# A change to a kernel

A Trainium2 kernel in raw Bass. Each change is traced through the code before it is run; then its result is given, and at the end why.

## The inputs

From the reference program:

~~~python
D_MODEL = 1024
BATCH = 1
SEQ = 512
DEPTH = 1
POOL_WINDOWS = (2, 4, 8, 16)
N_POOL_GROUPS = len(POOL_WINDOWS)
POOL_WIDTH = D_MODEL
POOL_GROUP = POOL_WIDTH // N_POOL_GROUPS
HEAD_DIM = 64
N_Q_HEADS = D_MODEL // HEAD_DIM
N_KV_HEADS = 2
GQA_GROUP = N_Q_HEADS // N_KV_HEADS
WINDOW = 128
BLOCK = 128
ROPE_DIM = HEAD_DIM // 4
ROPE_THETA = 500000.0
Q_WIDTH = N_Q_HEADS * HEAD_DIM
KV_WIDTH = N_KV_HEADS * HEAD_DIM
D_FF = 2816
CONV_WIDTH = 3
EPS = 1e-6
IN_WIDTH = POOL_WIDTH + Q_WIDTH + 2 * KV_WIDTH + 2 * D_MODEL
N_META = 16
GRID_W = 64
DN_HEADS = 4
DN_HEAD_DIM = 128
DN_WIDTH = DN_HEADS * DN_HEAD_DIM
DN_CHUNK = 64
CONV_W = 5
AT_Q_HEADS = 8
AT_KV_HEADS = 2
AT_HEAD_DIM = 64
AT_WIDTH = AT_Q_HEADS * AT_HEAD_DIM
AT_KV_WIDTH = AT_KV_HEADS * AT_HEAD_DIM
Q_BLOCK = 128
ROPE_THETA_2 = 10000.0
ROPE_AXIS_DIM = AT_HEAD_DIM // 2
D_FF_2 = 4 * D_MODEL
MIX_WIDTH = DN_WIDTH + AT_WIDTH
IN_COLS = 4 * DN_WIDTH + 4 * DN_HEADS + AT_WIDTH + 2 * AT_KV_WIDTH
def setup_inputs(seed=0):
    out = dict(first_inputs(seed))
    for name, value in second_inputs(seed + 1).items():
        if name != "x":
            out[name + "_2"] = value
    return out
def setup_inputs(seed=0):
    import zlib
    import numpy as np
    out = dict(_drawn_inputs(seed))
    spreads = {}
    factors = {'q_norm': 8.0,
     'k_norm': 8.0,
     'sinks': 53.69,
     'conv_b': 3.098,
     'dn_out_norm_2': 11.736,
     'q_norm_2': 24.29,
     'k_norm_2': 24.654,
     'norm_mix_pre_2': 2.869,
     'norm_mix_post_2': 4.116,
     'norm_mlp_pre_2': 15.132,
     'norm_mlp_post_2': 57.929}
    for name, (base, spread) in spreads.items():
        noise = np.random.default_rng([zlib.crc32(name.encode()), seed]).standard_normal(out[name].shape)
        drawn = base * np.exp(spread * noise) if base else spread * noise
        out[name] = __import__('jax').numpy.asarray(drawn.astype(out[name].dtype))
    for name, factor in factors.items():
        out[name] = (out[name] * factor).astype(out[name].dtype)
    return out
~~~

## The kernel

This version passes the check below. Parts that the changes do not touch are left out, as marked.

~~~python
from contextlib import ExitStack
import concourse.bass as bass
import numpy as np
from concourse import mybir
P = 128
F32 = mybir.dt.float32
F32R = mybir.dt.float32r
I32 = mybir.dt.int32
ALU = mybir.AluOpType
ACT = mybir.ActivationFunctionType
AX = mybir.AxisListType.X
T = 512
META = 16
L = META + T
HALF = L // 2
D = 1024
KT = D // P
# ... lines 18 to 33 left out
U_DN2 = U_AT2 + 6
# ... lines 35 to 106 left out
def wait(eng, sem, value):
    if isinstance(value, int) and value <= 0:
        return
    eng.wait_ge(sem, value)
# ... lines 111 to 129 left out
def build(nc, w_stream, w_ba, x_t, vec, cst, cst1, cst2, pos, out):
    ctx = ExitStack()
    with ctx:
# ... lines 133 to 136 left out
        ps = ctx.enter_context(nc.psum_tensor("ps", [P, 8, 512], F32))
        raw = [sb(f"raw{i}", [P, 8, P]) for i in range(2)]
        w_hi = [sb(f"w_hi{i}", [P, 8, P], F32R) for i in range(4)]
        w_lo = [sb(f"w_lo{i}", [P, 8, P], F32R) for i in range(4)]
        xT = sb("xT", [P, KT, L])
        h_hi = sb("h_hi", [P, KT, L], F32R)
        h_lo = sb("h_lo", [P, KT, L], F32R)
# ... lines 144 to 200 left out
        DQ, DK, DV = ar(4, L), ar(4, L), ar(4, L)
        DZ = ar(4, T)
        AQ = ar(4, T)
        OD = ar(4, T)
# ... lines 205 to 211 left out
        x5 = ar(2, L + 4)
        y5, e5, r5, i5 = ar(L), ar(L), ar(L), ar(L)
        s5 = OD[:, 0:2, :].rearrange("p a b -> p (a b)")[:, 0:L]
# ... lines 215 to 227 left out
        split_done = [sem(f"split_done{i}") for i in range(4)]
        unit_done = [sem(f"unit_done{i}") for i in range(4)]
# ... lines 230 to 238 left out
        S = {n: sem(n) for n in names}
# ... lines 240 to 243 left out
        def rounds(u, i=0):
            return u // 4 + i + 1
        def product(eng, u, i=0):
            eng.wait_ge(unit_done[u % 4], rounds(u, i))
# ... lines 248 to 255 left out
        REAL = slice(META, L)
        halves = [slice(0, HALF), slice(HALF, L)]
        block = ctx.enter_context(nc.Block())
        @block.sync
        def _(sp):
            for k in range(0, KT, 4):
                sp.dma_start(xT[:, k:k + 4, :], x_t[:, k:k + 4, :]).then_inc(S["x_loaded"], 16)
            sp.dma_start(V[:], vec).then_inc(S["v_loaded"], 16)
            def load(i):
                for j in range(4):
                    if j >= 2:
                        sp.wait_ge(split_done[j - 2], i + 1)
                    elif not isinstance(i, int) or i > 0:
                        sp.wait_ge(split_done[j + 2], i)
# ... lines 270 to 284 left out
            for f in range(KT):
                sp.wait_ge(S["x_ready"], 24 + f + 1)
                sp.dma_start(out[:, f, :], xT[:, f, REAL]).then_inc(S["out_done"], 16)
            sp.wait_ge(S["out_done"], 16 * KT)
        @block.gpsimd
        def _(pool):
            def split(i):
                for j in range(4):
                    pool.wait_ge(raw_ready[j % 2], 16 * (2 * i + j // 2 + 1))
                    if not isinstance(i, int) or i > 0:
                        pool.wait_ge(unit_done[j], i)
                    pool.nop(nofuse=True)
                    pool.wait_ge(S["ones_ready"], 1)
                    pool.tensor_scalar(w_hi[j][:], raw[j % 2][:], 1.0, 1.0, ALU.mult, ALU.mult).then_inc(S["pool_step"], 1)
                    pool.wait_ge(S["pool_step"], 4 * i + j + 1)
                    pool.tensor_tensor(w_lo[j][:], raw[j % 2][:], w_hi[j][:], ALU.subtract).then_inc(split_done[j], 1)
# ... lines 301 to 314 left out
        def _(act):
            step = Steps(act, S["act_step"])
            def a(o, i, f, **kw):
                return nc.scalar.activation(o, i, f, **kw)
            def square(n, f, src, cols):
                wait(act, S["sq_used"], 8 * n + f - 1)
                a(n_sq[:, f % 2, 0:cols], src, ACT.Square).then_inc(S["sq_ready"], 1)
            def root(n, src, dst):
                act.wait_ge(S["sq_used"], 8 * (n + 1))
                a(dst, src, ACT.Sqrt, scale=1.0 / D, bias=cst_ap("eps", 1)).then_inc(S["rs_ready"], 1)
            def high(n, cols):
                for f in range(KT):
                    act.wait_ge(S["hn_ready"], 8 * n + f + 1)
                    a(h_hi[:, f, cols], n_h[:, f % 2, 0:cols.stop - cols.start], ACT.Copy).then_inc(S["hi_ready"], 1)
            act.wait_ge(S["c_loaded"], 16)
            act.wait_ge(S["x_loaded"], 32)
            for f in range(KT):
# ... lines 332 to 340 left out
            def qk_in(t, n, u, gain):
                product(act, u)
                wait(act, S["qk_side"], t - 1)
                wait(act, S["qk_dve"], t - 1)
                if t == 0:
                    act.wait_ge(S["rope_ready"], 4)
                a(sqb[:, t % 2, :], ps[:, n % 2, :], ACT.Square)
# ... lines 348 to 369 left out
            def gate(i):
# ... lines 371 to 377 left out
                else:
                    wait(act, S["gp_done"], i - 9)
# ... lines 380 to 384 left out
            def exps(n):
                s = sm[n % 2] if n >= 4 else sm[n % 2][:, :, P:2 * P]
                act.wait_ge(S["mx_ready"], n + 1)
                b = 16 * (n % 2)
                for m in range(4):
                    a(s[:, m, :], s[:, m, :], ACT.Exp, bias=small[:, b + m:b + m + 1], accum_out=small[:, b + 8 + m:b + 9 + m])
                a(small[:, b + 12:b + 16], small[:, b + 4:b + 8], ACT.Exp).then_inc(S["exp_ready"], 1)
            def turned(n):
                act.wait_ge(S["pT_ready"], n + 1)
                wait(act, S["pv_done"], n)
# ... lines 395 to 407 stand in the diff
                square(1, f, xT[:, f, REAL], T)
            root(1, ps[:, 7, :], n_rs[:, 0:T])
            high(2, REAL)
            def up(i):
                for h in range(2):
                    j = 2 * i + h
                    for e, dst in ((0, cg), (1, cv)):
                        q = 2 * h + e
                        product(act, U_UP + q, i)
                        if isinstance(i, int):
                            wait(act, S["m1_ready"], j - 1)
                        else:
                            act.wait_ge(S["m1_ready"], 2 * i + (h - 1))
                        a(dst[:, h, :], ps[:, q, :], ACT.Identity, scale=V[:, ds(j + VOFF["conv_w"] + 2 * 2 * FT + e * FT)],
# ... lines 422 to 425 left out
            def m_high(src, n0, cnt):
                def body(i):
                    for j in range(4):
                        k = 4 * i + j
                        if isinstance(i, int):
                            wait(act, unit_done[(us + j) % 4], ring_before(us, j, i))
                        else:
                            act.wait_ge(unit_done[(us + j) % 4], ring_before(us, j, i))
                        a(g_hi[:, j, :], src[:, ds(k), :].rearrange("p a b -> p (a b)"), ACT.Copy).then_inc(S["ms_hi"], 1)
# ... lines 435 to 441 left out
            for j in range(2):
                act.wait_ge(unit_done[(us + j) % 4], ring_before(us, j, 5))
                a(g_hi[:, j, :], M1[:, 20 + j, :], ACT.Copy).then_inc(S["ms_hi"], 1)
            for f in range(KT):
# ... lines 446 to 451 left out
            def two(t, n=0):
                return ps[:, 2 * (t % 2):2 * (t % 2) + 2, 0:HALF]
            def flat(x):
                return x.rearrange("p (a b) -> p a b", a=2)
            def k2_in(t, n, u, gain):
                product(act, u)
                wait(act, S["k2_side"], t)
                wait(act, S["k2_dve"], t)
                a(flat(s5), two(n), ACT.Square)
                a(flat(e5), two(n), ACT.Copy, scale=gain).then_inc(S["t2_read"], 1)
# ... lines 462 to 466 left out
            a(flat(x5[:, 1, 0:L]), two(1), ACT.Copy).then_inc(S["t2_read"], 1)
# ... lines 468 to 490 left out
            def exp2(n):
                act.wait_ge(S["mx2_ready"], n + 1)
                a(flat(pp[n % 2][:, 0:L]), ps[:, 4:6, 0:HALF], ACT.Exp, bias=small2[:, n % 2:n % 2 + 1],
                  accum_out=small2[:, 2 + n % 2:3 + n % 2]).then_inc(S["e2_ready"], 1)
            def turned2(n):
                act.wait_ge(S["pT2_ready"], n + 1)
# ... lines 497 to 532 stand in the diff
                        b, L0, L2 = lane[d], 4 * d, 4 * d + 2
                        r = slice(0, META if st < 0 else P)
                        w = META if st < 0 else P
                        if name == "E":
                            act.wait_ge(dn_v[d], dve_at(st, "D"))
                            if st >= 0:
                                a(b["QE"], ps[:, L0, :].rearrange("p (a b) -> p a b", b=P), ACT.Exp)
# ... lines 540 to 546 left out
            for h in range(4):
                act.wait_ge(dn_v[0], dve_at(NB - 1, "O"))
                act.wait_ge(dn_v[1], dve_at(NB - 1, "O"))
                wait(act, S["on_ss"], h - 1)
                a(n_sq[:, h % 2, 0:T], OD[:, h, :], ACT.Square).then_inc(S["on_sq"], 1)
                act.wait_ge(S["on_ss"], h + 1)
                wait(act, S["hn_ready"], 32 + h)
                a(n_rs[:, 0:T], ps[:, h % 2, :], ACT.Sqrt, scale=1.0 / P, bias=cst_ap("eps", 1)).then_inc(S["on_rs"], 1)
                act.wait_ge(S["hn_ready"], 32 + h + 1)
                a(h_hi[:, h, REAL], n_h[:, h % 2, 0:T], ACT.Copy).then_inc(S["hi_ready"], 1)
            for f in range(4, KT):
                act.wait_ge(S["hn_ready"], 32 + f + 1)
                a(h_hi[:, f, REAL], n_h[:, f % 2, 0:T], ACT.Copy).then_inc(S["hi_ready"], 1)
            mixb = F2
            for f in range(KT):
# ... lines 562 to 567 left out
            for f in range(KT):
# ... lines 569 to 572 left out
            def up2(i):
                for q in range(4):
                    product(act, U_UP2 + q, i)
                    if isinstance(i, int):
                        wait(act, S["m2_ready"], 4 * i + q - 3)
# ... lines 578 to 584 left out
            act.wait_ge(unit_done[(U_DOWN2 + 31) % 4], rounds(U_DOWN2 + 31))
            for f in range(KT):
# ... lines 587 to 590 left out
        def _(pe):
            mm = nc.tensor.matmul
            def unit(u, i, work):
                pe.wait_ge(split_done[u % 4], rounds(u, i))
                last = work(w_hi[u % 4], w_lo[u % 4])
                last.then_inc(unit_done[u % 4], 1)
            def tile(u, i, dst, pieces=(REAL,)):
                def work(hi, lo):
                    for k in range(KT):
                        for n, (w, h) in enumerate(((hi, h_hi), (hi, h_lo), (lo, h_hi))):
                            for p, cols in enumerate(pieces):
                                last = mm(dst[p], w[:, k, :], h[:, k, cols], start=(k == 0 and n == 0),
                                          stop=(k == KT - 1 and n == 2))
                    return last
                unit(u, i, work)
            def squares(n, f, dst, cols):
                pe.wait_ge(S["sq_ready"], 8 * n + f + 1)
                for p, c in enumerate(cols):
                    last = mm(dst[p], ones[:], n_sq[:, f % 2, c], start=(f == 0), stop=(f == KT - 1))
# ... lines 610 to 612 left out
            for f in range(KT):
                squares(0, f, [ps[:, 7, :]], ALL)
            pe.wait_ge(S["h_ready"], 8)
            for f in range(8):
                wait(pe, S["tile_read"], f - 1)
                tile(U_POOLIN + f, 0, [ps[:, f % 2, :]])
            def qk_side(t):
                pe.wait_ge(S["tile_read"], (9 if t == 0 else t + 10))
                wait(pe, S["qk_sqrt"], t - 1)
                wait(pe, S["qk_dve"], t - 1)
                mm(ps[:, 2 + t % 2, :], cst_ap("blk64"), sqb[:, t % 2, :], start=True, stop=True)
                mm(ps[:, 4 + t % 2, :], rot1, qgb[:, t % 2, :], start=True, stop=True).then_inc(S["qk_side"], 1)
# ... lines 625 to 630 left out
            for t in range(1, 9):
                pe.wait_ge(S["tile_read"], t + 8)
                tile(U_Q + t - 1, 0, [ps[:, (9 + t) % 2, :]])
                if t == 1:
                    pe.wait_ge(S["qk_dve"], 1)
                    mm(ps[:, 6, :], cst_ap("swap"), KA, start=True, stop=True).then_inc(S["kb_done"], 1)
# ... lines 637 to 644 left out
            def pooled(k):
                pe.wait_ge(S["win_ready"], 2 * k + 2)
                pe.wait_ge(S["pg_ready"], 2 * k + 2)
                def work(hi, lo):
                    for g in range(2):
                        for f in range(2):
                            for kk in range(2):
                                for n, (w, h) in enumerate(((hi, g_hi), (hi, g_lo), (lo, g_hi))):
                                    last = mm(ps[:, 2 + 2 * g + f, :], w[:, 4 * g + 2 * f + kk, :], h[:, 2 * g + kk, :],
# ... lines 654 to 668 left out
            def scores(n):
                blk, g, par = n // 4, n // 2 % 2, n % 2
                wait(pe, S["s_read"], n)
                K = KA if g == par else KB
                r = slice(64 * par, 64 * par + 64)
                c = slice((blk - 1) * P, (blk + 1) * P) if blk else slice(0, P)
                for m in range(4):
                    o = 256 * (m % 2) + (0 if blk else P)
                    last = mm(ps[:, 2 + m // 2, o:256 * (m % 2) + 256], Q[r, 4 * g + m, blk * P:(blk + 1) * P], K[r, c],
                              start=True, stop=True)
                last.then_inc(S["s_ready"], 1)
            def turn(n):
                blk = n // 4
                pe.wait_ge(S["p_ready"], n + 1)
                wait(pe, S["pT_copied"], n)
                for kb in range(0 if blk else 1, 2):
                    for m in range(4):
                        last = nc.tensor.transpose(ps[:, 4 + kb, m * P:(m + 1) * P], sm[n % 2][:, m, kb * P:(kb + 1) * P],
                                                   cst_ap("ident"))
                last.then_inc(S["pT_ready"], 1)
            def values(n):
                blk, g, par = n // 4, n // 2 % 2, n % 2
                pe.wait_ge(S["pT_copied"], n + 1)
                wait(pe, S["o_read"], n // 2 - 1)
                kbs = range(0 if blk else 1, 2)
                for kb in kbs:
# ... lines 695 to 710 stand in the diff
                if f < 2:
                    pe.wait_ge(S["tile_read"], 34)
                else:
                    pe.wait_ge(S["x_ready"], f - 1)
                tile(U_OUT + f, 0, [ps[:, f % 2, :]])
                if f:
# ... lines 717 to 719 left out
            def up(i):
                for q in range(4):
                    if isinstance(i, int):
                        wait(pe, S["up_read"], 4 * i + q - 3)
# ... lines 724 to 729 left out
            def down(us, n0, i, j, start, stop):
                pe.wait_ge(S["ms_ready"], n0 + 4 * i + j + 1)
                def work(hi, lo):
                    for f in range(KT):
                        for n, (w, h) in enumerate(((hi, g_hi), (hi, g_lo), (lo, g_hi))):
                            last = mm(ps[:, f, :], w[:, f, :], h[:, j, :], start=(start and n == 0), stop=(stop and n == 2),
# ... lines 736 to 747 left out
            for f in range(KT):
                squares(2, f, [ps[:, 0, 0:HALF], ps[:, 1, 0:HALF]], halves)
            pe.wait_ge(S["rs_ready"], 3)
            pe.wait_ge(S["h_ready"], 32)
            def two(t):
                return [ps[:, 2 * (t % 2), 0:HALF], ps[:, 2 * (t % 2) + 1, 0:HALF]]
            def wide(n, u):
                wait(pe, S["t2_read"], n - 1)
                tile(u, 0, two(n), halves)
            def k2_side(t):
                pe.wait_ge(S["t2_read"], 1 if t == 0 else t + 2)
                wait(pe, S["k2_sqrt"], t)
                wait(pe, S["k2_dve"], t)
# ... lines 761 to 763 left out
                for c in range(2):
                    mm(ps[:, 4 + c, 0:HALF], cst_ap("blk64"), s5[:, halves[c]], start=True, stop=True)
                for c in range(2):
                    last = mm(ps[:, 6 + c, 0:HALF], cst_ap("rot2"), e5[:, halves[c]], start=True, stop=True)
                last.then_inc(S["k2_side"], 1)
            wide(0, U_AT2)
            wide(1, U_AT2 + 1)
            k2_side(0)
            wide(2, U_AT2 + 2)
            pe.wait_ge(S["k2_dve"], 1)
            pe.wait_ge(S["k2_sqrt"], 1)
            for c in range(2):
                last = mm(ps[:, 4 + c, 0:HALF], cst_ap("swap"), AKA[:, halves[c]], start=True, stop=True)
            last.then_inc(S["kb2_done"], 1)
            pe.wait_ge(S["t2_read"], 2)
            for b in range(5):
                c0 = META + P * b if b < 4 else 0
                last = nc.tensor.transpose(ps[:, 6 + b // 4, (b % 4) * P:(b % 4) * P + P], x5[:, 1, c0:c0 + P], cst_ap("ident"))
            last.then_inc(S["v2_turned"], 1)
            for t in range(1, 5):
                k2_side(t)
                if t < 4:
                    wide(2 + t, U_AT2 + 2 + t)
            pe.wait_ge(S["k2_dve"], 5)
            pe.wait_ge(S["ba_split"], 2)
            for b in range(5):
                c0 = META + P * b if b < 4 else 0
                for k in range(KT):
                    for n, (h, w) in enumerate(((h_hi, wba_hi), (h_hi, wba_lo), (h_lo, wba_hi))):
                        last = mm(ps[:, 7, 16 * b:16 * b + 16], h[:, k, c0:c0 + P], w[:, k, :],
                                  start=(k == 0 and n == 0), stop=(k == KT - 1 and n == 2))
            last.then_inc(S["ba_done"], 1)
            pe.wait_ge(S["ba_ready"], 3)
            for b in range(5):
                r = slice(0, P if b < 4 else META)
                for d in range(2):
                    mm(ps[:, 6, 8 * b + 4 * d:8 * b + 4 * d + 4], cst_ap("upto_b" if d and b < 4 else "upto_f")[r, :],
                       G[r, b, 4 * d:4 * d + 4], start=True, stop=True)
                last = mm(ps[:, 6, 40 + 8 * b:48 + 8 * b], ones[r, :], G[r, b, :], start=True, stop=True)
# ... lines 803 to 805 left out
            def scores2(n):
                blk, h = n // 8, n % 8
                g, par = h // 4, h % 2
                wait(pe, S["e2_ready"], n)
                K = AKA if g == par else AKB
                r = slice(64 * par, 64 * par + 64)
                for c in range(2):
                    last = mm(ps[:, 4 + c, 0:HALF], AQ[r, h // 2, blk * P:(blk + 1) * P], K[r, halves[c]], start=True, stop=True)
                last.then_inc(S["s2_ready"], 1)
            def turn2(n):
                pe.wait_ge(S["p2_ready"], n + 1)
                wait(pe, S["pT2_copied"], n)
                for b in range(5):
                    c0 = META + P * b if b < 4 else 0
                    last = nc.tensor.transpose(ps[:, 6 + b // 4, (b % 4) * P:(b % 4) * P + P],
                                               pp[n % 2][:, c0:c0 + P], cst_ap("ident"))
                last.then_inc(S["pT2_ready"], 1)
            def values2(n):
                h = n % 8
                g, par = h // 4, h % 2
                pe.wait_ge(S["pT2_copied"], n + 1)
                wait(pe, S["o2_read"], n // 2)
                o = ps[64 * par:64 * par + 64, 7, 256:256 + P]
                for b in range(5):
                    r = slice(0, P if b < 4 else META)
                    last = mm(o, avtok[r, b, 64 * g:64 * g + 64], ppT[r, b, :], start=(b == 0), stop=(b == 4))
                last.then_inc(S["o2_done"], 1)
            def dn_sum(d):
                pe.wait_ge(S["dn_sq"], d + 1)
# ... lines 835 to 853 stand in the diff
                w = META if meta else P
                r = slice(0, w)
                for name in PE_M if meta else PE_R:
                    for d in range(2):
                        b = lane[d]
                        L0, L1, L2, L3 = (ps[:, 4 * d + n, :] for n in range(4))
                        blk = 4 if meta else (3 - st if d else st)
                        c0 = 0 if meta else META + P * blk
# ... lines 862 to 866 left out
                        if name == "A":
                            wait(pe, dn_v[d], dve_at(st - 1, "O") if st > 0 else (dve_at(-1, "O") if st == 0 else 0))
                            for h in range(4):
                                gb = G[r, blk, 4 * d + h:4 * d + h + 1].to_broadcast([w, w])
                                bb = BETA[r, blk, 4 * d + h:4 * d + h + 1].to_broadcast([w, w])
                                mm(hd(L0, h) if meta else L0[:, h * P:(h + 1) * P], gb, U_[r, r], start=True, stop=True)
                                mm(hd(L1, h), bb, cst_ap("ident")[r, r], start=True, stop=True)
                                mm(hd(L2, h), DK[:, h, cols], DK[:, h, cols], start=True, stop=True)
                                last = mm(hd(L3, h), DK[:, h, cols], DQ[:, h, cols], start=True, stop=True)
                        elif name == "T":
                            pe.wait_ge(dn_v[d], dve_at(st, "E"))
                            for h in range(4):
                                if meta:
                                    last = mm(hd(L2, h), b["X"][r, h, r], cst_ap("ident")[r, r], start=True, stop=True)
                                else:
                                    last = nc.tensor.transpose(hd(L2, h), b["X"][:, h, :], cst_ap("ident"))
                        elif name[0] == "P":
# ... lines 884 to 888 left out
                            for h in range(4):
                                last = mm(hd(L0, h), b["EM"][r, h, r], b["X"][r, h, r], start=True, stop=True)
                        elif name[:2] == "XY":
# ... lines 892 to 894 left out
                            for h in range(4):
                                if not final:
                                    mm(hd(L1, h), b["Y"][r, h, r], b["P"][r, h, r], start=True, stop=True)
                                last = mm(hd(L2, h), b["P"][r, h, r], b["Y"][r, h, r], start=True, stop=True)
                        elif name == "KV":
                            pe.wait_ge(dn_v[d], dve_at(st, "XY3" if meta else "XY6"))
                            kc = slice(c0, c0 + P)
                            for h in range(4):
                                nc.tensor.transpose(L0[:, h * P:(h + 1) * P], DK[:, h, kc], cst_ap("ident"))
                                last = nc.tensor.transpose(L3[:, h * P:(h + 1) * P], DV[:, h, kc], cst_ap("ident"))
                        elif name == "KS":
                            for h in range(4):
                                last = mm(L1[:, h * P:(h + 1) * P], DK[:, h, cols], ST[d][:, h, :], start=True, stop=True)
                        elif name == "VN":
                            pe.wait_ge(dn_v[d], dve_at(st, "KV" if meta else "R"))
                            R = b["X"] if meta else b["P"]
                            for h in range(4):
                                last = mm(L2[r, h * P:(h + 1) * P], b["Y"][r, h, r], R[r, h, :], start=True, stop=True)
                        elif name == "OS":
                            pe.wait_ge(dn_a[d], act_at(st, "VN"))
                            for h in range(4):
                                hc = slice(h * P, (h + 1) * P)
                                if not meta:
                                    mm(L3[:, hc], ST[d][:, h, :], b["QE"][:, h, :], start=True, stop=False)
                                    mm(L3[:, hc], b["EM"][:, h, :], b["QD"][:, h, :], start=False, stop=True)
                                last = mm(L0[:, hc], b["AT"][r, h, :], b["EM"][r, h, :], start=True, stop=True)
                        last.then_inc(dn_pe[d], 1)
            for h in range(4):
                pe.wait_ge(S["on_sq"], h + 1)
                wait(pe, S["on_rs"], h - 1)
                mm(ps[:, h % 2, :], ones[:], n_sq[:, h % 2, 0:T], start=True, stop=True).then_inc(S["on_ss"], 1)
            pe.wait_ge(S["h_ready"], 40)
            pe.wait_ge(S["on_rs"], 4)
            for f in range(KT):
                wait(pe, S["sq_ready"], 24 + f - 1 if f > 1 else 0)
# ... lines 930 to 934 left out
            for f in range(KT):
                squares(4, f, [ps[:, 7, :]], ALL)
            pe.wait_ge(S["h_ready"], 48)
            def up2(i):
                for q in range(4):
                    if isinstance(i, int):
                        wait(pe, S["relu_ready"], 4 * i + q - 3)
# ... lines 942 to 949 left out
            for f in range(KT):
                squares(5, f, [ps[:, 0, :]], ALL)
        @block.vector
        def _(dve):
# ... lines 954 to 959 left out
            def parts(n, cols, normal):
                w = cols.stop - cols.start
                def low(f):
                    dve.wait_ge(S["hi_ready"], 8 * n + f + 1)
                    v.tensor_tensor(h_lo[:, f, cols], n_h[:, f % 2, 0:w], h_hi[:, f, cols], ALU.subtract).then_inc(S["h_ready"], 1)
                for f in range(KT):
# ... lines 966 to 970 left out
                low(KT - 1)
            def gained(name, cols):
                w = cols.stop - cols.start
                def normal(f, dst):
                    v.scalar_tensor_tensor(out=dst, in0=xT[:, f, cols], scalar=vcol(name, f), in1=n_ri[:, 0:w],
# ... lines 976 to 978 left out
            v.memset(U[:, :, 0:META], 0.0)
            dve.wait_ge(S["v_loaded"], 16)
            for name, n, c in (("q_norm", 1, 0.125), ("q_norm2", 1, 0.125), ("b_gate", 16, 0.5), ("pool_scale", 8, 0.5),
                               ("dn_norm", 1, 0.5)):
# ... lines 983 to 992 left out
            step(v.tensor_scalar(ab, ab, big, None, ALU.add))
# ... lines 994 to 996 left out
            src = ang
            for c, dst in ((6.28125, nrd), (0.0019340515136718750, ang), (1.2556659146e-06, nrd)):
                step(v.scalar_tensor_tensor(out=dst, in0=ab, scalar=-c, in1=src, op0=ALU.mult, op1=ALU.add))
                step.settle()
                src = dst
# ... lines 1002 to 1008 left out
            def windows(g):
                u2 = U[:, 2 * g:2 * g + 2, :]
                dve.wait_ge(S["tile_read"], 2 * g + 2)
                wait(dve, S["win_ready"], g)
                src, d = u2, 1
                for n in range(g + 1):
                    dst = (W0, W1)[n % 2]
                    lo = 2 * d - 1
                    step(v.tensor_tensor(dst[:, :, lo:L], src[:, :, lo:L], src[:, :, lo - d:L - d], ALU.add))
                    step.settle()
                    src, d = dst, 2 * d
                other = W1 if src is W0 else W0
                cnt = cnt16[:, 16 * g:16 * g + 16].unsqueeze(1).to_broadcast([P, 2, 16])
                step(v.tensor_tensor(other[:, :, 0:16], src[:, :, META:META + 16], cnt, ALU.mult))
                step.settle()
                step(v.tensor_tensor(u2[:, :, META:META + 16], other[:, :, 0:16], u2[:, :, META:META + 16], ALU.subtract))
                v.scalar_tensor_tensor(out=u2[:, :, META + 16:L], in0=src[:, :, META + 16:L], scalar=1.0 / d,
                                       in1=u2[:, :, META + 16:L], op0=ALU.mult, op1=ALU.subtract).then_inc(S["win_ready"], 1)
# ... lines 1027 to 1035 left out
            def qk(t):
# ... lines 1037 to 1040 left out
                wait(dve, S["qk_dve"], t)
# ... lines 1042 to 1045 left out
                step(v.tensor_tensor(t1, t1, t2, ALU.add))
# ... lines 1047 to 1067 left out
            def masked_max(n):
                b = 16 * (n % 2)
                lo = 0 if n >= 4 else P
                s = sm[n % 2][:, :, lo:256]
                dve.wait_ge(S["s_ready"], n + 1)
                wait(dve, S["pT_ready"], n - 1)
                m = band[:, lo:256].unsqueeze(1).to_broadcast([P, 4, 256 - lo])
                v.tensor_tensor(s, ps[:, 2:4, :].rearrange("p a (b c) -> p (a b) c", c=256)[:, :, lo:256], m, ALU.add
                                ).then_inc(S["s_read"], 1)
                dve.wait_ge(S["s_read"], n + 1)
                step(v.tensor_reduce(small[:, b + 8:b + 12], s, AX, ALU.max))
                step.settle()
                hs = V[:, VOFF["sinks"] + 4 * (n % 4):VOFF["sinks"] + 4 * (n % 4) + 4]
                step(v.tensor_tensor(small[:, b + 8:b + 12], small[:, b + 8:b + 12], hs, ALU.max))
                step.settle()
                step(v.tensor_scalar(small[:, b:b + 4], small[:, b + 8:b + 12], -1.0, None, ALU.mult))
                step.settle()
                v.tensor_tensor(small[:, b + 4:b + 8], small[:, b:b + 4], hs, ALU.add).then_inc(S["mx_ready"], 1)
            def normalise(n):
                b = 16 * (n % 2)
                lo = 0 if n >= 4 else P
                s = sm[n % 2][:, :, lo:256]
                dve.wait_ge(S["exp_ready"], n + 1)
                den = small[:, b + 8:b + 12]
                step(v.tensor_tensor(den, den, small[:, b + 12:b + 16], ALU.add))
                step.settle()
                step(v.reciprocal(den, den))
                step.settle()
                v.tensor_tensor(s, s, den.unsqueeze(2).to_broadcast([P, 4, 256 - lo]), ALU.mult).then_inc(S["p_ready"], 1)
            def gate_pool(i):
                dve.wait_ge(S["tile_read"], 26 + i + 1)
                dve.wait_ge(S["pm_read"], 8)
                v.scalar_tensor_tensor(out=U[:, i, REAL], in0=tg[:, i % 2, :], scalar=1.0, in1=U[:, i, REAL],
                                       op0=ALU.add, op1=ALU.mult).then_inc(S["gp_done"], 1)
            def attn_out(n):
                blk, g = n // 4, n // 2 % 2
# ... lines 1104 to 1119 stand in the diff
                    dve.wait_ge(S["o_read"], 8)
                    dve.wait_ge(S["tile_read"], 34)
                step(v.scalar_tensor_tensor(out=GA[:, f, :], in0=GA[:, f, :], scalar=1.0, in1=Q[:, f, :], op0=ALU.add, op1=ALU.mult))
                step.settle()
                v.scalar_tensor_tensor(out=dst, in0=GA[:, f, :], scalar=0.5, in1=U[:, f, REAL], op0=ALU.mult, op1=ALU.add
                                       ).then_inc(S["hn_ready"], 1)
            parts(1, REAL, mixed)
            for f in range(KT):
                product(dve, U_OUT + f)
                v.tensor_tensor(xT[:, f, REAL], xT[:, f, REAL], ps[:, f % 2, :], ALU.add).then_inc(S["x_ready"], 1)
            inverse_root(1, T)
            parts(2, REAL, gained("ffn_norm", REAL))
            def up(i):
                for h in range(2):
                    j = 2 * i + h
                    for e, dst in ((0, cg), (1, cv)):
# ... lines 1136 to 1138 left out
                        v.scalar_tensor_tensor(out=dst[:, h, 1:T], in0=ps[:, q, 0:T - 1], scalar=V[:, ds(j + (w + 2 * FT))],
                                               in1=dst[:, h, 1:T], op0=ALU.mult, op1=ALU.add).then_inc(S["dve_up"], 1)
                        dve.wait_ge(S["dve_up"], 4 * i + q + 1)
                        v.scalar_tensor_tensor(out=dst[:, h, 2:T], in0=ps[:, q, 0:T - 2], scalar=V[:, ds(j + w)],
                                               in1=dst[:, h, 2:T], op0=ALU.mult, op1=ALU.add).then_inc(S["up_read"], 1)
# ... lines 1144 to 1148 left out
            def m_low(src, n0, j, i):
                dve.wait_ge(S["ms_hi"], n0 + 4 * i + j + 1)
                v.tensor_tensor(g_lo[:, j, :], src[:, ds(4 * i + j), :].rearrange("p a b -> p (a b)"), g_hi[:, j, :],
                                ALU.subtract).then_inc(S["ms_ready"], 1)
            def low4(src, n0):
                def body(i):
                    for j in range(4):
                        m_low(src, n0, j, i)
# ... lines 1157 to 1162 left out
            for f in range(KT):
                v.tensor_tensor(xT[:, f, REAL], xT[:, f, REAL], ps[:, f, :], ALU.add).then_inc(S["x_ready"], 1)
# ... lines 1165 to 1171 left out
            for t in range(5):
# ... lines 1173 to 1175 left out
                wait(dve, S["k2_dve"], t)
                step(v.reciprocal(i5, r5))
                step(v.tensor_tensor(y5, e5, c2, ALU.mult))
                step(v.tensor_tensor(flat(x5[:, 0, 0:L]), ps[:, 6:8, 0:HALF], flat(s2), ALU.mult))
                step.settle()
                step(v.tensor_tensor(y5, y5, x5[:, 0, 0:L], ALU.add))
                step.settle()
                if t == 0:
                    v.tensor_tensor(AKA, y5, i5, ALU.mult).then_inc(S["k2_dve"], 1)
                else:
                    v.tensor_tensor(AQ[:, t - 1, :], y5[:, REAL], i5[:, REAL], ALU.mult).then_inc(S["k2_dve"], 1)
            v.memset(x5[:, :, 0:2], 0.0)
            v.memset(x5[:, :, L + 2:L + 4], 0.0).then_inc(S["pads_ready"], 1)
# ... lines 1189 to 1192 left out
            step(v.tensor_tensor(tb[1], a_ps, row("dt_bias"), ALU.add))
# ... lines 1194 to 1198 left out
            v.tensor_scalar(tb[3], tb[2], 1.0, None, ALU.add).then_inc(S["ba_ready"], 1)
# ... lines 1200 to 1209 left out
            step(v.tensor_tensor(GCC, GCC, tb[1], ALU.add))
            step.settle()
            dve.wait_ge(S["tab_ready"], 2)
            step(v.tensor_tensor(GCC, GCC, NBE, ALU.add))
# ... lines 1214 to 1216 left out
            step(v.tensor_scalar(BETA, tb[0], 0.5, 0.5, ALU.mult, ALU.add))
# ... lines 1218 to 1226 left out
            def max2(n):
                dve.wait_ge(S["s2_ready"], n + 1)
                v.tensor_reduce(small2[:, n % 2:n % 2 + 1], ps[:, 4:6, 0:HALF], mybir.AxisListType.XY, ALU.max, negate=True
                                ).then_inc(S["mx2_ready"], 1)
            def norm2(n):
                rs2 = small2[:, 2 + n % 2:3 + n % 2]
                dve.wait_ge(S["e2_ready"], n + 1)
                step(v.reciprocal(rs2, rs2))
                step.settle()
                v.tensor_scalar(pp[n % 2][:, 0:L], pp[n % 2][:, 0:L], rs2, None, ALU.mult).then_inc(S["p2_ready"], 1)
            def out2(n):
                if n % 2:
# ... lines 1239 to 1254 stand in the diff
                    ins = v.scalar_tensor_tensor(out=y5, in0=x5[:, d % 2, j:j + L], scalar=vcol("dconv", 12 * j + d), in1=y5,
                                                 op0=ALU.mult, op1=ALU.add)
                    if n < 3:
                        step(ins)
# ... lines 1259 to 1281 stand in the diff
                r = slice(0, w)
                for name in DVE_M if meta else DVE_R:
                    for d in range(2):
                        b = lane[d]
                        L0, L1, L2, L3 = (ps[:, 4 * d + n, :].rearrange("p (a b) -> p a b", b=P) for n in range(4))
                        if meta:
# ... lines 1288 to 1291 left out
                        c0 = META + P * blk
# ... lines 1293 to 1305 left out
                        elif name == "E":
                            dve.wait_ge(dn_a[d], act_at(st, "E"))
                            step(v.tensor_tensor(EM, EM, U_, ALU.mult))
                            if not meta:
                                step(v.tensor_tensor(b["QE"], b["QE"], DQ[:, :, c0:c0 + P], ALU.mult))
# ... lines 1311 to 1339 left out
                        elif name == "R":
# ... lines 1341 to 1344 left out
                            last = v.tensor_tensor(b["P"], b["P"], b["X"], ALU.add)
                        elif name == "O":
# ... lines 1347 to 1349 left out
                            else:
# ... lines 1351 to 1353 left out
                                else:
                                    step(v.tensor_tensor(o, o, L3, ALU.add))
# ... lines 1356 to 1358 left out
                                last = v.tensor_tensor(ST[d], ST[d], L0, ALU.add)
                        last.then_inc(dn_v[d], 1)
            def heads(f, dst):
                if f < 4:
                    dve.wait_ge(S["on_rs"], f + 1)
                    wait(dve, S["hn_ready"], 32 + f)
                    step(v.reciprocal(n_ri[:, 0:T], n_rs[:, 0:T]))
                    step.settle()
                    step(v.scalar_tensor_tensor(out=OD[:, f, :], in0=OD[:, f, :], scalar=vcol("dn_norm"), in1=n_ri[:, 0:T],
                                                op0=ALU.mult, op1=ALU.mult))
                    step.settle()
                    v.tensor_tensor(dst, OD[:, f, :], DZ[:, f, :], ALU.mult).then_inc(S["hn_ready"], 1)
                else:
                    v.tensor_copy(dst, AQ[:, f - 4, :]).then_inc(S["hn_ready"], 1)
            parts(4, REAL, heads)
            mixb = F2
            def add_normed(src, name, f):
                step(v.scalar_tensor_tensor(out=src[:, f, :], in0=src[:, f, :], scalar=vcol(name, f), in1=n_ri[:, 0:T],
                                            op0=ALU.mult, op1=ALU.mult))
                step.settle()
                v.tensor_tensor(xT[:, f, REAL], xT[:, f, REAL], src[:, f, :], ALU.add).then_inc(S["x_ready"], 1)
            inverse_root(3, T)
            for f in range(KT):
# ... lines 1382 to 1393 left out
            for f in range(KT):
# ... lines 1395 to 1400 left out
def kernel(**inputs):
    import concourse.bacc as _bacc
    from concourse.bass_utils import run_bass_kernel_spmd as _run
    I = {k: np.asarray(v) for k, v in inputs.items()}
# ... lines 1405 to 1413 left out
    w_ba = np.ascontiguousarray(w_in2[:, 2048:2064].reshape(KT, P, 16).transpose(1, 0, 2).reshape(P, KT * 16))
    x = np.concatenate([I["meta_tokens_2"], I["x"][0]])
    x_t = np.ascontiguousarray(x.T.reshape(KT, P, L).transpose(1, 0, 2))
# ... lines 1417 to 1437 left out
~~~

## The check

Each version is built for the chip and then run in the instruction-level simulator with its race detector on. The run must end, and the outputs must be finite and agree with the reference within bounds. A version can fail by a data race, a semaphore race, a deadlock, NaN or inf, wrong values, a read of memory that it has not written, or a refusal by the build. The simulator fills memory that was never written with NaN and refuses most reads of bytes that still belong to an earlier tile.

## Change 1, to the kernel above

~~~diff
--- before.py
+++ after.py
@@ -395,13 +395,13 @@
                 if n >= 4:
                     a(pT[:, 0, :], ps[:, 4, :], ACT.Copy)
                 a(pT[:, 1, :], ps[:, 5, :], ACT.Copy).then_inc(S["pT_copied"], 1)
+            exps(0)
+            exps(1)
             for n in range(16):
-                exps(n)
-                if n:
-                    turned(n - 1)
+                turned(n)
                 if n < 14:
+                    exps(n + 2)
                     gate(n + 2)
-            turned(15)
             high(1, REAL)
             for f in range(KT):
                 act.wait_ge(S["x_ready"], f + 1)
@@ -497,36 +497,46 @@
                 wait(act, S["o2_done"], n)
                 a(ppT[:, 0:4, :].rearrange("p a b -> p (a b)"), ps[:, 6, :], ACT.Copy)
                 a(ppT[:, 4, :], ps[:, 7, 0:P], ACT.Copy).then_inc(S["pT2_copied"], 1)
-            def dn_in(d):
+            def dn_copy(d):
                 product(act, U_DN2 + d)
-                wait(act, S["dn_ready"], d - 1)
+                wait(act, S["dn_c"], d - 1)
                 a(flat(x5[:, d % 2, 2:L + 2]), two(d), ACT.Copy).then_inc(S["t2_read"], 1)
                 if d < 12:
-                    wait(act, S["dn_ready"], d)
+                    wait(act, S["dn_c"], d)
                     act.wait_ge(S["t2_read"], 6 + d + 1)
                     a(y5, x5[:, d % 2, 2:L + 2], ACT.Copy, scale=vcol("dconv", 24 + d)).then_inc(S["c_act"], 1)
+            def dn_tanh(d):
+                wait(act, S["dn_c"], d)
+                if d < 12:
                     act.wait_ge(S["dn_dve"], d + 1)
                     a(e5, y5, ACT.Tanh, scale=0.5).then_inc(S["c_act"], 1)
                 else:
-                    wait(act, S["dn_ready"], d)
                     act.wait_ge(S["t2_read"], 6 + d + 1)
                     a(e5[:, 0:T], x5[:, d % 2, 2 + META:2 + L], ACT.Tanh, scale=0.5).then_inc(S["c_act"], 1)
-            def dn_norm(d):
+            def dn_square(d):
                 act.wait_ge(S["dn_c"], d + 1)
-                src = (DQ if d < 4 else DK)[:, d % 4, :]
-                a(s5, src, ACT.Square).then_inc(S["dn_sq"], 1)
+                a(s5, (DQ if d < 4 else DK)[:, d % 4, :], ACT.Square).then_inc(S["dn_sq"], 1)
+            def dn_root(d):
                 act.wait_ge(S["dn_ss"], d + 1)
+                wait(act, S["dn_ready"], d)
                 q = d < 4
                 a(flat(r5), two(d), ACT.Sqrt, scale=float(P) if q else 1.0, bias=cst_ap("eps512" if q else "eps4", 1)
                   ).then_inc(S["dn_sqrt"], 1)
-            for d in range(16):
-                dn_in(d)
-                exp2(2 * d)
-                turned2(2 * d)
-                if d < 8:
-                    dn_norm(d)
-                exp2(2 * d + 1)
-                turned2(2 * d + 1)
+            exp2(0)
+            exp2(1)
+            for n in range(32):
+                d = n // 2
+                turned2(n)
+                if n < 30:
+                    exp2(n + 2)
+                if n % 2 == 0:
+                    if 1 <= d <= 8:
+                        dn_root(d - 1)
+                    dn_copy(d)
+                else:
+                    dn_tanh(d)
+                    if d < 8:
+                        dn_square(d)
             for st in range(-1, NB):
                 for i, name in enumerate(ACT_M if st < 0 else ACT_R):
                     for d in range(2):
@@ -695,16 +705,15 @@
                     last = mm(ps[64 * par:64 * par + 64, 6 + n // 2 % 2, :], vtok[:, blk - 1 + kb, 64 * g:64 * g + 64],
                               pT[:, kb, :], start=(kb == kbs[0]), stop=(kb == 1))
                 last.then_inc(S["pv_done"], 1)
+            scores(0)
+            scores(1)
             for n in range(16):
-                scores(n)
-                if n:
-                    turn(n - 1)
+                turn(n)
+                if n < 14:
+                    scores(n + 2)
+                values(n)
                 if n < 14:
                     gate(n + 2)
-                if n:
-                    values(n - 1)
-            turn(15)
-            values(15)
             pe.wait_ge(S["h_ready"], 16)
             pe.wait_ge(S["o_read"], 8)
             for f in range(KT):
@@ -835,19 +844,36 @@
                 for c in range(2):
                     last = mm(two(d)[c], ones[:], s5[:, halves[c]], start=True, stop=True)
                 last.then_inc(S["dn_ss"], 1)
-            for d in range(16):
-                if d >= 2:
-                    wait(pe, S["dn_sqrt"], min(d - 1, 8))
-                wide(6 + d, U_DN2 + d)
-                scores2(2 * d)
-                turn2(2 * d)
-                values2(2 * d)
-                if d < 8:
+            def wide_half(d, part):
+                u = U_DN2 + d
+                if part == 0:
+                    wait(pe, S["t2_read"], 6 + d - 1)
+                    if d >= 2:
+                        wait(pe, S["dn_sqrt"], min(d - 1, 8))
+                    pe.wait_ge(split_done[u % 4], rounds(u))
+                for k in range(4 * part, 4 * part + 4):
+                    for n, (w, h) in enumerate(((w_hi, h_hi), (w_hi, h_lo), (w_lo, h_hi))):
+                        for c in range(2):
+                            last = mm(two(d)[c], w[u % 4][:, k, :], h[:, k, halves[c]], start=(k == 0 and n == 0),
+                                      stop=(k == KT - 1 and n == 2))
+                if part == 1:
+                    last.then_inc(unit_done[u % 4], 1)
+            scores2(0)
+            wide_half(0, 0)
+            scores2(1)
+            wide_half(0, 1)
+            for n in range(32):
+                d = n // 2
+                turn2(n)
+                if n < 30:
+                    scores2(n + 2)
+                values2(n)
+                if d < 15:
+                    wide_half(d + 1, n % 2)
+                if n % 2 and d < 8:
                     dn_sum(d)
-                scores2(2 * d + 1)
-                turn2(2 * d + 1)
-                values2(2 * d + 1)
-            pe.wait_ge(S["dn_ready"], 16)
+            pe.wait_ge(S["dn_ready"], 8)
+            pe.wait_ge(S["dn_c"], 16)
             pe.wait_ge(S["o2_read"], 16)
             for st in range(-1, NB):
                 meta = st < 0
@@ -1104,16 +1130,18 @@
                 dve.wait_ge(S["pv_done"], n + 1)
                 v.tensor_copy(Q[:, 4 * g:4 * g + 4, blk * P:(blk + 1) * P],
                               ps[:, 6 + n // 2 % 2, :].rearrange("p (a b) -> p a b", b=P)).then_inc(S["o_read"], 1)
+            masked_max(0)
+            masked_max(1)
+            normalise(0)
             for n in range(16):
-                masked_max(n)
-                if n:
-                    normalise(n - 1)
-                if n >= 2 and n % 2 == 0:
-                    attn_out(n - 1)
+                if n < 14:
+                    masked_max(n + 2)
+                if n < 15:
+                    normalise(n + 1)
+                if n % 2:
+                    attn_out(n)
                 if 7 <= n < 15:
                     gate_pool(n - 7)
-            normalise(15)
-            attn_out(15)
             def mixed(f, dst):
                 if f == 0:
                     dve.wait_ge(S["gp_done"], 8)
@@ -1239,16 +1267,7 @@
                     dve.wait_ge(S["o2_done"], n + 1)
                     blk, h = n // 8, n % 8
                     v.tensor_copy(AQ[:, h // 2, blk * P:(blk + 1) * P], ps[:, 7, 256:256 + P]).then_inc(S["o2_read"], 1)
-            def attention2(n):
-                max2(n)
-                norm2(n)
-                out2(n)
             def conv(d):
-                if d >= 12:
-                    dve.wait_ge(S["c_act"], 24 + d - 12 + 1)
-                    v.scalar_tensor_tensor(out=DZ[:, d - 12, :], in0=e5[:, 0:T], scalar=1.0, in1=x5[:, d % 2, 2 + META:2 + L],
-                                           op0=ALU.add, op1=ALU.mult).then_inc(S["dn_ready"], 1)
-                    return
                 dve.wait_ge(S["c_act"], 2 * d + 1)
                 dve.wait_ge(S["pads_ready"], 1)
                 for n, j in enumerate((0, 1, 3, 4)):
@@ -1259,23 +1278,38 @@
                         step.settle()
                     else:
                         ins.then_inc(S["dn_dve"], 1)
-                dve.wait_ge(S["dn_dve"], d + 1)
-                dve.wait_ge(S["c_act"], 2 * d + 2)
-                dst = (DQ, DK, DV)[d // 4][:, d % 4, :]
-                v.scalar_tensor_tensor(out=dst, in0=e5, scalar=1.0, in1=y5, op0=ALU.add, op1=ALU.mult
-                                       ).then_inc(S["dn_c" if d < 8 else "dn_ready"], 1)
+            def silu(d):
+                if d < 12:
+                    dve.wait_ge(S["dn_dve"], d + 1)
+                    dve.wait_ge(S["c_act"], 2 * d + 2)
+                    v.scalar_tensor_tensor(out=(DQ, DK, DV)[d // 4][:, d % 4, :], in0=e5, scalar=1.0, in1=y5, op0=ALU.add,
+                                           op1=ALU.mult).then_inc(S["dn_c"], 1)
+                else:
+                    dve.wait_ge(S["c_act"], 24 + d - 12 + 1)
+                    v.scalar_tensor_tensor(out=DZ[:, d - 12, :], in0=e5[:, 0:T], scalar=1.0, in1=x5[:, d % 2, 2 + META:2 + L],
+                                           op0=ALU.add, op1=ALU.mult).then_inc(S["dn_c"], 1)
             def conv_norm(d):
                 dst = (DQ if d < 4 else DK)[:, d % 4, :]
                 dve.wait_ge(S["dn_sqrt"], d + 1)
                 step(v.reciprocal(i5, r5))
                 step.settle()
                 v.tensor_tensor(dst, dst, i5, ALU.mult).then_inc(S["dn_ready"], 1)
-            for d in range(16):
-                conv(d)
-                attention2(2 * d)
-                if d < 8:
-                    conv_norm(d)
-                attention2(2 * d + 1)
+            for n in range(2):
+                max2(n)
+                norm2(n)
+            for n in range(32):
+                d = n // 2
+                if n < 30:
+                    max2(n + 2)
+                if n % 2 == 0 and d < 12:
+                    conv(d)
+                if n < 30:
+                    norm2(n + 2)
+                if n % 2:
+                    out2(n)
+                    silu(d)
+                    if 1 <= d <= 8:
+                        conv_norm(d - 1)
             for st in range(-1, NB):
                 meta = st < 0
                 w = META if meta else P
~~~

### Trace

1. Inventory of the diff, in its order.
- ACT, first attention: `exps(0)`, `exps(1)` hoisted; the loop is `turned(n)`, `exps(n + 2)`, `gate(n + 2)`. Touches sm, small, pT, banks 4-5.
- ACT, second part: `dn_in`/`dn_norm` split into `dn_copy`, `dn_tanh`, `dn_square`, `dn_root`; `exp2` runs two heads ahead. Waits move from dn_ready to dn_c. Touches x5, y5, e5, s5, r5, pp, banks 0-7.
- PE, first attention: `scores` two ahead, `values(n)` right after. Banks 2-7.
- PE, second: `wide` cut into `wide_half`, `scores2` two ahead; final waits are dn_ready 8 and dn_c 16.
- DVE, first: `masked_max` two ahead, `normalise` one ahead.
- DVE, second: `attention2` removed; `silu` split from `conv`; `max2`/`norm2` two ahead; `out2(n)` after `norm2(n + 2)`.

2. First attention, progress. `scores(1)` needs s_read 1 from `masked_max(0)`. `turn(0)` needs p_ready 1 from `normalise(0)`, which needs `exps(0)`. Middle trip n=8: `turn(8)` needs p_ready 9 (DVE trip 7) and pT_copied 8 (ACT trip 7). `scores(10)` needs s_read 10 (DVE trip 7). `masked_max(10)` needs s_ready 11 and pT_ready 9, both from PE trip 8. `normalise(9)` needs `exps(9)`, ACT trip 7. Last trip: `turn(15)` needs p_ready 16 from `normalise(15)` at n=14; `attn_out(15)` needs pv_done 16. No cycle appears in the printed lines.

3. First attention, buffers. Can `masked_max(n + 2)` overwrite sm still being transposed? `wait(dve, S["pT_ready"], n - 1)` with n+2 gives pT_ready n+1, so `turn(n)` is complete. `small` is reused only after `normalise(n)`, since turn(n) waited p_ready n+1. Banks 2-3 are protected by s_read, 4-5 by pT_copied. Banks 6/7 alternate by pair: `values(4)` waits o_read 1. `attn_out(n)` overwrites only the Q columns whose scores are finished.

4. First attention, gates. `gate(n + 2)` waits gp_done n-7; DVE trip n-1 supplies it through `gate_pool(n-8)`, which needs tile_read n+19, earlier than this gate. The PE gate's body is left out, and its order among units is unchanged.

5. Second attention, progress. Prelude: `scores2(1)` needs e2_ready 1 from `exp2(0)`, which needs `max2(0)`. For d=5, n=10: ACT `turned2(10)`, `exp2(12)` (needs `max2(12)`, which needs `scores2(12)` after `turn2(10)`), `dn_root(4)` (needs dn_ss 5 from PE trip 9 and dn_ready 4 from `conv_norm(3)`, DVE trip 9), `dn_copy(5)` (needs the unit finished by `wide_half(5, 1)` in PE trip 9). DVE `conv(5)` needs c_act 11, from that copy. Trip 11: `silu(5)` needs c_act 12 from `dn_tanh(5)`, then `dn_square(5)`, then `dn_sum(5)`. Counts close for d>=12 too: c_act 24+d-11. dn_ready ends at 8 and dn_c at 16, matching the new waits.

6. Second attention, SBUF. x5[d%2] is rewritten after dn_c d-1, so `silu(d-2)` is over. y5 and e5 wait dn_c d. s5: `dn_square(d)` follows `dn_root(d-1)`, which waited dn_ss d. r5: `wait(act, S["dn_ready"], d)` puts `conv_norm(d-1)` first. pp[n%2]: `exp2(n + 2)` follows `turned2(n)`, which waited pT2_ready n+1. These hold.

7. Banks 0-5. `scores2(n + 2)` waits e2_ready n+2, so exp2(n+1) has read 4-5. `wide_half(d, 0)` waits t2_read 5+d, which is `dn_copy(d-2)`, and dn_sqrt min(d-1, 8), which is `dn_root(d-2)` while that exists.

8. Bank 7 is shared: `turn2` writes columns 0:128 (b=4), `values2` writes columns 256:384, `turned2` reads `ps[:, 7, 0:P]`, `out2` reads `ps[:, 7, 256:256 + P]`. Is `out2(n-1)` ordered before `turn2(n)`? In the old code, p2_ready n+1 came from `norm2(n)`, issued on DVE after `out2(n-1)`, so the wait covered it. Now `norm2(n)` runs in DVE trip n-2, while `out2(n-1)` runs in trip n-1. That cover is gone.

9. Does something else supply it? For d<8, yes: `dn_sum(d)` sits between them and needs dn_sq d+1, from `dn_square(d)` after dn_c d+1, from `silu(d)`, issued after `out2(2d+1)` on the strict FIFO of VectorE. From d=8 on, `if n % 2 and d < 8` drops it. Take n=18: after `values2(17)` PE runs `wide_half(9, 1)`, which has no wait, then `turn2(18)`. Its waits are p2_ready 19 (`norm2(18)`, DVE trip 16) and pT2_copied 18 (`turned2(17)`, finished before `values2(17)`). Neither follows `out2(17)`, which starts only at o2_done 18. The o2_read wait of `values2(18)` comes after the transposes.

10. So the bank 7 transpose of `turn2(18)` and DVE's read in `out2(17)` are unordered. `turned2(18)` on ACT waits only pT2_ready 19 and o2_done 18, so it is unordered with the same read too. The same holds at n=20 through 30. The columns are disjoint, so bytes would survive, yet the Trainium skill's page on PSUM says two engines in one bank and quadrant at once collide whatever the columns. Mitigating: `wide_half(9, 1)` is 24 matmuls, probably long enough for `exp2(19)`, `norm2(19)` and `out2(17)` to finish first. It is a gap in time, not a wait.

11. Weighing. Progress, SBUF reuse and values appear sound. The one fault is the lost bank 7 order from d=8 onward, absent on every wait path printed. A detector working from ordering at bank level should flag it; one working on bytes or actual overlap might let it through. The forecast is a data race by PSUM bank conflict, between `out2(17)` and `turn2(18)`.

Verdict before the run: it fails with a data race (chance of passing: 36 in 100).

### Result

The version failed with a data race.

~~~text
PsumBankConflict: PSUM bank conflict (core 0): PE WRITE(ps) and the earlier DVE READ(ps) both use PSUM bank 7, partitions 0-31, and nothing orders them: the earlier instruction is DVE instruction #633 and engine PE is only synchronized with DVE instructions through #629.
Prior Instruction I-9086 : DVE TensorCopy wait:S[o2_done]>=18 out=[dt.float32@arena_set+8640:[[22080, 128], [1, 128]]] in=[dt.float32@ps_set+3840:[[4096, 128], [1, 128]]]  update:S[o2_read]++1
Current Instruction I-5206 :  PE Matmult out=[dt.float32@ps_set+3584:[[4096, 128], [1, 128]]] in=[dt.float32@C_set:[[2564, 128], [1, 128]], dt.float32@arena_set+18864:[[22080, 128], [1, 128]]] start_tensor_calc=True stop_tensor_calc=True is_transpose=True tile_size=(128, 128) tile_position=(0, 0)  update:S[pT2_ready]++1
~~~

## Trying a fix

Steps 8 to 10 found this: the DVE read waiting on `o2_done` 18 is `out2(17)`, and the transpose at `ps_set+3584`, bank 7, is `turn2(18)`. `turn2` needs `o2_read` at `n // 2` before its transposes; waiting there covers every later pair.

~~~diff
--- before.py
+++ after.py
@@ -825,4 +825,5 @@
                 pe.wait_ge(S["p2_ready"], n + 1)
                 wait(pe, S["pT2_copied"], n)
+                wait(pe, S["o2_read"], n // 2)
                 for b in range(5):
                     c0 = META + P * b if b < 4 else 0
~~~

For even n the count n // 2 is reached by `out2(n - 1)`, so its bank 7 read precedes the transposes, and `turned2(n)` follows through `pT2_ready`. No cycle appears: `out2(n - 1)` needs `values2(n - 1)`, `scores2(n + 1)` and `exp2(n + 1)`, all fed by earlier PE work. For odd n the count was already met. The remaining risk is a fault after head 18 in the recurrence, whose left-out lines the new entry counts might upset. Chance of passing: 87 in 100.

The patched version passed the check.

The run confirms the cause and the forecast's account of the lost order; the patched version was not run on a chip. The wait cures the fault. It gives up the overlap of the copy in `out2(n - 1)` with the bank 6 transposes of an even `turn2(n)` from n=18 on; up to n=16 `dn_sum` already ordered them. The code shows a narrower place for it, just before the `b == 4` transpose. The older `o2_read` wait in `values2` is now redundant.

## Why change 1 failed

The deciding rule is that two engines using one PSUM bank and quadrant need an order whatever the columns; the message and the Trainium skill's PSUM page both give it. Before the change, `p2_ready` covered the read through the queue order of DVE. By that page a chip raises PSUM_COLLISION and can return wrong data if the accesses overlap; this pair was not run on a chip.

The trace in hindsight. The forecast was right. Steps 8 and 9 decided it: the lost order through `norm2(n)`, then `dn_sum` ending after d=7, with n=18 the first open trip. One statement is too wide: step 10's "n=20 through 30" holds for the even n only, since `out2` copies only at odd n and, before an odd `turn2(n)`, `values2(n - 1)` has already waited for the latest copy.

Step 4 rested partly on left-out gate lines, and step 10's "probably long enough" was a guess about timing. The result settles step 11's doubt: the checker judges by synchronization and by bank, so disjoint columns and a time gap do not excuse the pair. Step 10's second pair, `turned2(18)` on ACT against the same read, was not reported; in the patched version `turn2` orders it as well, through `pT2_ready`.

To carry over. When a software-pipelining change issues a producer such as `norm2` earlier than a PSUM access that used to precede it, check every wait that covered that access by queue order, per bank and quadrant rather than per column, including the trips after a conditional block such as `dn_sum` stops.
